# A change to a kernel

A Trainium2 kernel in raw Bass. Each change is traced through the code before it is run; then its result is given, and at the end why.

## The inputs

From the reference program:

~~~python
D_MODEL = 1024
BATCH = 1
SEQ = 512
DEPTH = 1
ATTN_HEADS = 8
ATTN_KV_HEADS = 2
ATTN_GROUP = ATTN_HEADS // ATTN_KV_HEADS
ATTN_HEAD_DIM = 64
ATTN_WIDTH = ATTN_HEADS * ATTN_HEAD_DIM
KV_WIDTH = ATTN_KV_HEADS * ATTN_HEAD_DIM
WINDOW = 128
ATTN_BLOCK = 128
HGRN_HEADS = 4
HGRN_DK = 128
HGRN_DV = 128
HGRN_WIDTH = HGRN_HEADS * HGRN_DK
HGRN_V_WIDTH = HGRN_HEADS * HGRN_DV
HGRN_CHUNK = 32
N_BRANCHES = 2
IN_WIDTH = ATTN_WIDTH + 2 * KV_WIDTH + 2 * HGRN_WIDTH + 2 * HGRN_V_WIDTH + N_BRANCHES * D_MODEL
PEER_HEADS = 8
PEER_N_KEYS = 128
PEER_N_EXPERTS = PEER_N_KEYS * PEER_N_KEYS
PEER_KEY_DIM = 128
PEER_TOPK = 16
PEER_TOKEN_BLOCK = 128
EPS = 1e-6
MASK_VALUE = -1e30
NSA_HEADS = 8
NSA_KV_GROUPS = 2
NSA_HPG = NSA_HEADS // NSA_KV_GROUPS
NSA_HEAD_DIM = 64
NSA_WIDTH = NSA_HEADS * NSA_HEAD_DIM
NSA_KV_WIDTH = NSA_KV_GROUPS * NSA_HEAD_DIM
CMP_BLOCK = 32
CMP_STRIDE = 16
CMP_HIDDEN = 128
SLC_BLOCK = 64
SLC_TOPK = 16
WINDOW_2 = 512
N_BRANCH = 3
MLA_HEADS = 8
def setup_inputs(seed=0):
    out = dict(first_inputs(seed))
    for name, value in second_inputs(seed + 1).items():
        if name != "x":
            out[name + "_2"] = value
    return out
def setup_inputs(seed=0):
    import zlib
    import numpy as np
    out = dict(_drawn_inputs(seed))
    spreads = {}
    factors = {'hgrn_lb_logits': 4.482,
     'hgrn_norm_g': 3.29,
     'norm_final_g': 2.875,
     'ada_b_2': 8.0,
     'norm_g_2': 8.0,
     'cmp_pos_2': 8.0,
     'cmp_k_w1_2': 6.258,
     'cmp_k_w2_2': 5.691,
     'q_norm_g_2': 8.0,
     'w_q_up_2': 2.933,
     'kv_norm_g_2': 8.0,
     'final_norm_g_2': 2.843}
    for name, (base, spread) in spreads.items():
        noise = np.random.default_rng([zlib.crc32(name.encode()), seed]).standard_normal(out[name].shape)
        drawn = base * np.exp(spread * noise) if base else spread * noise
        out[name] = __import__('jax').numpy.asarray(drawn.astype(out[name].dtype))
    for name, factor in factors.items():
        out[name] = (out[name] * factor).astype(out[name].dtype)
    return out
~~~

## The kernel

This version passes the check below. Parts that the changes do not touch are left out, as marked.

~~~python
from contextlib import ExitStack
import numpy as np
import concourse.bass as bass
from concourse import mybir
F32 = mybir.dt.float32
F32R = mybir.dt.float32r
BF16 = mybir.dt.bfloat16
I32 = mybir.dt.int32
U32 = mybir.dt.uint32
ALU = mybir.AluOpType
ACT = mybir.ActivationFunctionType
AX = mybir.AxisListType
P = 128
T = 512
NT = T // P
D = 1024
KD = D // P
HEADS = 8
NEG = -1e30
HG = 4
CHUNK = 32
EXP_N = 128
# ... lines 23 to 29 stand in the diff
for _n, _w in (("norm_mix_g", 8), ("hgrn_norm_g", 1), ("norm_ffn_g", 8), ("norm_final_g", 8), ("lb0", 4), ("lb1", 4),
               ("ada_b", 24), ("norm_g_2", 8), ("q_norm_g", 2), ("kv_norm_g", 1), ("final_norm_g", 8), ("c", 8)):
    VEC[_n] = (_at, _w)
    _at += _w
NVEC = _at
CST = {}
_at = 0
for _n, _w in (("ident", 128), ("mean1024", 128), ("mean128", 128), ("mean256", 128), ("hgrn_mask", 128),
               ("rot64", 128), ("rot32", 32), ("inv64", 1), ("inv32", 1), ("eps", 1), ("iota", 128), ("iota16", 16),
               ("cmp_mask", 4 * 32)):
    CST[_n] = (_at, _w)
    _at += _w
NCST = _at
CSB = {"ident": (0, 128), "causal": (128, 128), "alibi": (256, 8 * 256), "cmp_bias": (256 + 2048, 4 * 256)}
# ... lines 44 to 50 stand in the diff
    PAN[_n] = _at
    _at += _w
NPAN = _at
def program(nc, io):
    top = ExitStack()
    def sb(stack, name, shape, dt=F32):
        return stack.enter_context(nc.sbuf_tensor(name, shape, dt))
    used = set()
    def sems(stack, names):
        out = [stack.enter_context(nc.semaphore(n)) for n in names.split()]
        used.update(s.num for s in out)
        return out
    def recycle():
# ... lines 64 to 66 left out
        with nc.Block() as block:
            @block.sync
            def _(sp):
                for lo, hi in zip(starts, ends):
                    sp.sem_clear(range(lo, hi + 1))
        used.clear()
    ps = top.enter_context(nc.psum_tensor("ps", [P, 8, 512], F32))
# ... lines 74 to 78 left out
    vecs = sb(top, "vecs", [P, NVEC])
    mod = sb(top, "mod", [P, 24])
    gain2 = sb(top, "gain2", [P, KD])
# ... lines 82 to 90 left out
    class Chain:
        def __init__(self, eng, sem):
            self.eng, self.sem, self.n = eng, sem, 0
        def __call__(self, ins):
            self.n += 1
            ins.then_inc(self.sem, 1)
            self.eng.wait_ge(self.sem, self.n)
    with ExitStack() as st:
        (loaded,) = sems(st, "const_loaded")
        block = st.enter_context(nc.Block())
        @block.sync
        def _(sp):
            sp.dma_start(xT[:], io["x"]).then_inc(loaded, 16)
            sp.dma_start(vecs[:], io["vecs"]).then_inc(loaded, 16)
            sp.dma_start(cf[:], io["cf"]).then_inc(loaded, 16)
            sp.dma_start(cb[:].bitcast(mybir.dt.uint16), io["cb"]).then_inc(loaded, 16)
            sp.wait_ge(loaded, 64)
    def norm_stage(name, src, kt, mean, gain, shift=None, dst_hi=None, dst_lo=None, dst=None):
        with ExitStack() as st:
# ... lines 110 to 128 left out
            def _(pe):
                for k in range(kt):
                    pe.wait_ge(sq_ready, k + 1)
                    nc.tensor.matmul(ps[:, 0], mean, sq[:, k % 2], start=k == 0, stop=k == kt - 1).then_inc(sum_step, 1)
# ... lines 133 to 148 left out
            if dst is None:
                @block.gpsimd
                def _(pool):
                    for k in range(kt):
# ... lines 153 to 164 stand in the diff
            wlo = sb(st, name + "_wlo", [P, 2, KD, P], F32R)
            hi_ready, lo_ready, bank_ready, evac_act, evac_dve, dve, actc = sems(
                st, " ".join(f"{name}_{x}" for x in "hi_ready lo_ready bank_ready evac_act evac_dve dve act".split()))
            loaded = sems(st, " ".join(f"{name}_loaded{i}" for i in range(RING)))
            block = st.enter_context(nc.Block())
            def wait_out(eng, u):
                on = specs[u]["on"]
                eng.wait_ge(evac_act if on == "act" else evac_dve, sum(s["on"] == on for s in specs[:u + 1]))
# ... lines 173 to 187 stand in the diff
                for i in range(n + 2):
                    if i < n:
                        act.wait_ge(loaded[i % RING], 16 * (i // RING + 1))
                        if i >= 2:
                            act.wait_ge(bank_ready, last_use[i - 2] + 1)
# ... lines 193 to 199 stand in the diff
                for i in range(n):
                    pool.wait_ge(hi_ready, i + 1)
                    nc.gpsimd.tensor_tensor(wlo[:, i % 2], raw[:, i % RING], whi[:, i % 2].bitcast(F32),
                                            ALU.subtract).then_inc(lo_ready, 1)
            @block.vector
            def _(v):
                chain = Chain(v, dve)
                for u, s in enumerate(specs):
                    if s["on"] == "dve":
                        evac(v, u, chain)
# ... lines 210 to 228 stand in the diff
                    for t in tiles:
                        for x, (w, a) in enumerate(passes):
                            for k in ks:
                                weight = w[:, i % 2, k - ks[0] + s.get("w0", 0)]
                                if s["kind"] == "V":
# ... lines 234 to 241 stand in the diff
    ALLK = list(range(KD))
    act_src = (act_hi, act_lo, ALLK)
    def a_copy(dst):
        return lambda bank, chain: nc.scalar.activation(dst, bank, ACT.Copy)
    def a_func(dst, f):
# ... lines 247 to 258 stand in the diff
            scores_ready, negmax_ready, exp_ready, prob_ready, turned, copied, pv_done, unit_out, dve, sinkexp = sems(
                st, " ".join(f"{name}_{x}" for x in names))
            block = st.enter_context(nc.Block())
# ... lines 262 to 271 stand in the diff
                    u = unit_of[g]
                    un = units[u]
# ... lines 274 to 276 left out
                    bank = ps[:, 5 + u % 2]
# ... lines 278 to 280 left out
                    mm.then_inc(pv_done, 1)
                for i in range(n + 3):
                    if i < n:
# ... lines 284 to 293 left out
                        mm.then_inc(scores_ready, 1)
                    if i >= 2 and i - 2 < n:
# ... lines 296 to 299 left out
                            pe.wait_ge(copied, j - NPT + 1)
                        bank = ps[:, 3 + j % NPT]
# ... lines 302 to 309 stand in the diff
                                pv(g)
            @block.vector
            def _(v):
                chain = Chain(v, dve)
                def finish(j):
# ... lines 315 to 323 left out
                    nc.vector.tensor_scalar(pr, pr, r[:, 2:3], None, ALU.mult).then_inc(prob_ready, 1)
                done = 0
                for j in range(n + 4):
                    if j < n:
# ... lines 328 to 333 left out
                        if job["sink"] is not None:
                            chain(nc.vector.tensor_scalar(m[:, 1:2], m[:, 0:1], job["scale"], job["sink"], ALU.mult, ALU.max))
                            nc.vector.tensor_scalar(m[:, 1:2], m[:, 1:2], -1.0, None, ALU.mult).then_inc(negmax_ready, 1)
                        else:
                            nc.vector.tensor_scalar(m[:, 1:2], m[:, 0:1], -job["scale"], None, ALU.mult).then_inc(negmax_ready, 1)
                    if 1 <= j <= n:
                        finish(j - 1)
                    while done < len(units) and j >= 4 and last_job[units[done]["groups"][-1]] <= j - 4:
# ... lines 342 to 349 stand in the diff
                    job = jobs[j]
                    g = job["group"]
                    act.wait_ge(turned, j + 1)
                    if g >= 2:
                        act.wait_ge(pv_done, g - 1)
                    q, chunks = job["query"], job["n"] // P
                    c0 = job["chunk0"]
# ... lines 357 to 364 stand in the diff
                        act.wait_ge(negmax_ready, j + 1)
                        if j >= NPB:
                            act.wait_ge(turned, j - NPB + 1)
# ... lines 368 to 382 left out
    y_hi = sb(b1, "y_hi", [P, KD, T], F32R)
    y_lo = sb(b1, "y_lo", [P, KD, T], F32R)
    b1h = ExitStack()
    hq = sb(b1h, "hq", [P, HG, T])
# ... lines 387 to 392 stand in the diff
    vt = sb(b1a, "vt", [P, NT, P])
    def use(kind, on, evac, **more):
# ... lines 395 to 407 stand in the diff
        sinks = sb(st, "sinks", [P, HEADS])
        (sk,) = sems(st, "sinks_loaded")
        with nc.Block() as block:
            @block.sync
# ... lines 412 to 418 stand in the diff
            base, i = 64 * (h // 4), h % 4
            for b in range(NT):
# ... lines 421 to 424 left out
                jobs.append(dict(scores=[(qT[rows, i, b * P:(b + 1) * P], kT[rows, k0:k0 + nk], 0, nk)], n=nk,
                                 scale=0.125, bias=[(cb[:, a0:a0 + nk], 0, nk)], gate=None, sink=sinks[:, h:h + 1],
                                 group=g, query=b, chunk0=2 - nk // P))
        def window_pv():
            def pv(g, bank, pt):
# ... lines 430 to 432 left out
                for b in range(NT):
                    for c in ((1,) if b == 0 else (0, 1)):
                        kt = b - 1 + c
                        out.append((vt[:, kt, 64 * half:64 * half + 64], pt[:, c, b * P:(b + 1) * P],
# ... lines 437 to 518 stand in the diff
            for t in range(NT):
                act.wait_ge(S["o"], t + 1)
                nc.scalar.activation(hf[:, :, t * P:(t + 1) * P], ps[:, 6 + t % 2].rearrange("p (h s) -> p h s", h=HG),
# ... lines 522 to 559 stand in the diff
                if c % 4 == 0:
                    t = c // 4
# ... lines 562 to 567 left out
                    ins.then_inc(S["am"], 1)
                if c < NC_ - 1:
# ... lines 570 to 594 stand in the diff
                for h in range(HG):
                    s = slice(t * P, (t + 1) * P)
                    mm = nc.tensor.matmul(ps[:, 2 + t % 2, h * P:(h + 1) * P], kinv[:, h, s], hq[:, h, s], start=True, stop=True)
                mm.then_inc(S["a"], 1)
            def ds(c):
                t, r = c // 4, slice(CHUNK * (c % 4), CHUNK * (c % 4) + CHUNK)
                pe.wait_ge(S["tokc"], t + 1)
                if c >= 2:
                    pe.wait_ge(S["stt"], c - 1)
                for h in range(HG):
                    mm = nc.tensor.matmul(ps[:, 4 + c % 2, h * P:(h + 1) * P], tok[r, h, t], hv[r, h, t], start=True, stop=True)
                mm.then_inc(S["ds"], 1)
            def out(t):
                pe.wait_ge(S["am"], t + 1)
                if t >= 2:
                    pe.wait_ge(S["oe"], t - 1)
                pe.wait_ge(S["stt"], 4 * t + 3)
                for h in range(HG):
                    bank = ps[:, 6 + t % 2, h * P:(h + 1) * P]
                    nc.tensor.matmul(bank, hv[:, h, t], at[:, t % 2, h], start=True, stop=False, skip_group_check=True)
# ... lines 615 to 621 stand in the diff
            for c in range(NC_):
                if c < NC_ - 1:
# ... lines 624 to 628 left out
    with ExitStack() as st:
# ... lines 630 to 633 left out
        S = dict(zip(names, sems(st, " ".join("hn_" + x for x in names))))
        block = st.enter_context(nc.Block())
        @block.scalar
        def _(act):
            nc.scalar.activation(sq[:], hf[:], ACT.Square).then_inc(S["sq"], 1)
# ... lines 639 to 647 left out
        def _(pe):
            pe.wait_ge(S["sq"], 1)
            for h in range(HG):
                nc.tensor.matmul(ps[:, h], cst("mean128"), sq[:, h], start=True, stop=True).then_inc(S["mean"], 1)
# ... lines 652 to 666 left out
    with ExitStack() as st:
        ga = sb(st, "ga", [P, 2, T])
        gh = sb(st, "gh", [P, 2, T])
        part = sb(st, "part", [P, 2, T])
        m_hi = sb(st, "m_hi", [P, KD, T], F32R)
        m_lo = sb(st, "m_lo", [P, KD, T], F32R)
        specs = []
# ... lines 674 to 676 left out
            def f(bank, chain):
                chain(nc.vector.tensor_tensor(gh[:, m % 2], bank, gh[:, m % 2], ALU.mult))
                chain(nc.vector.tensor_tensor(part[:, m % 2], part[:, m % 2], gh[:, m % 2], ALU.add))
                chain(nc.vector.tensor_copy(m_hi[:, m], part[:, m % 2]))
                return nc.vector.tensor_tensor(m_lo[:, m], part[:, m % 2], m_hi[:, m].bitcast(F32), ALU.subtract)
            return f
        for m in range(KD):
            u = 4 * m
            free = [u - 5] if m >= 2 else []
            specs.append(use("T", "act", a_func(ga[:, m % 2], ACT.Sigmoid), pre=free))
            specs.append(use("T", "act", a_func(gh[:, m % 2], ACT.Sigmoid), pre=free))
# ... lines 688 to 694 stand in the diff
    recycle()
    if io["stop"] == "mix":
# ... lines 697 to 702 left out
    HP = 2 * HEADS
    with ExitStack() as st:
# ... lines 705 to 722 left out
        with ExitStack() as stq:
            NQ = 4
# ... lines 725 to 727 left out
            def scores(i):
                def f(bank):
                    if i == 0:
                        nc.tensor.wait_ge(keys_loaded, 16)
                    for t in range(NT):
                        mm = nc.tensor.matmul(bank[:, t * P:(t + 1) * P], q_ring[:, i % NQ, t * P:(t + 1) * P], keys[:, i],
                                              start=True, stop=True)
                    return mm
                return f
            def rank(i):
                return lambda bank, chain: top16(chain, NT, lambda t: bank[:, t * P:(t + 1) * P],
                                                 lambda t: val[:, t, i // 2, i % 2], lambda t: idx[:, t, i // 2, i % 2])
            with nc.Block() as block:
                @block.sync
                def _(sp):
                    sp.dma_start(keys[:], io["keys"]).then_inc(keys_loaded, 16)
            specs = []
            place = {}
            order = [("q", 0)] + [x for i in range(1, HP) for x in (("q", i), ("s", i - 1))] + [("s", HP - 1)]
            for u, x in enumerate(order):
                place[x] = u
            for kind, i in order:
                if kind == "q":
# ... lines 751 to 757 stand in the diff
            cand = sb(stq, "cand", [P, HEADS, 256])
            best = sb(stq, "best", [P, NT, HEADS, TOPK])
            pos = sb(stq, "pos", [P, HEADS, TOPK], U32)
            posh = sb(stq, "posh", [P, 2, HEADS, TOPK], U32)
            posf = sb(stq, "posf", [P, 2, HEADS * TOPK])
            onehot = sb(stq, "onehot", [P, 2, 2, HEADS, TOPK, TOPK])
# ... lines 764 to 772 stand in the diff
                def pick_sum(t):
# ... lines 774 to 779 left out
                for t in range(NT):
# ... lines 781 to 791 left out
                    ins.then_inc(S["place"], 1)
                    nc.vector.tensor_tensor(gate[:, t], best[:, t], best[:, t, :, 0:1].broadcast_to([P, HEADS, TOPK]),
                                            ALU.subtract).then_inc(S["shifted"], 1)
# ... lines 795 to 799 left out
                for t in range(NT):
# ... lines 801 to 806 stand in the diff
            @block.gpsimd
            def _(pool):
                for t in range(NT):
                    pool.wait_ge(S["place"], t + 1)
                    for a in range(2):
                        ins = nc.gpsimd.tensor_tensor(onehot[:, t % 2, a], onehot[:, t % 2, a],
                                                      idf[:, t, :, a].unsqueeze(2).broadcast_to([P, HEADS, TOPK, TOPK]), ALU.mult)
# ... lines 814 to 819 stand in the diff
            def _(pe):
                def turn(a, src):
# ... lines 822 to 827 stand in the diff
                turn(0, pick[:, 0])
                turn(1, pick[:, 1]).then_inc(S["turned"], 1)
# ... lines 830 to 833 left out
    with ExitStack() as st:
# ... lines 835 to 838 left out
        row_hot, col_hot, hot, built, copied = sems(st, "g_row_hot g_col_hot g_hot g_built g_copied")
        stored = sems(st, "g_stored0 g_stored1")
        block = st.enter_context(nc.Block())
# ... lines 842 to 899 left out
        def _(sp):
            for t in range(NT):
                sp.wait_ge(copied, (t + 1) * PER)
                sp.dma_start(gates.rearrange("c r t -> r c t")[:, :, t * P:(t + 1) * P], stage[:, t % 2]).then_inc(stored[t % 2], 16)
            for k in range(2):
                sp.wait_ge(stored[k], 16 * NT // 2)
# ... lines 906 to 908 left out
    with ExitStack() as st:
# ... lines 910 to 921 left out
        S = dict(zip(names, sems(st, " ".join("ex_" + x for x in names))))
# ... lines 923 to 925 left out
        block = st.enter_context(nc.Block())
        OB = 4
# ... lines 928 to 978 left out
        def _(pool):
            def split_v(j, k):
                pool.wait_ge(S["vhi"], j + 1)
                nc.gpsimd.tensor_tensor(vlo[:, k], vraw[:, k % GRP], vhi[:, k].bitcast(F32), ALU.subtract).then_inc(S["vlo"], 1)
            with pool.Fori(0, NG) as g:
                for k in range(GRP):
                    split_v(g * GRP + k, k)
# ... lines 986 to 1072 left out
    specs = [use("T", "act", a_copy(q2[:, i])) for i in range(4)]
    specs += [use("T", "dve", v_copy(kc2[:])), use("T", "dve", v_copy(vc2[:])), use("T", "dve", v_copy(ks2[:])),
              use("V", "dve", v_copy(merged_tiles(vs2[:]))), use("T", "dve", v_copy(kw2[:])),
              use("V", "dve", v_copy(merged_tiles(vw2[:]))), use("V", "act", a_func(merged_tiles(glt[:]), ACT.Sigmoid)),
# ... lines 1077 to 1097 left out
            def _(sp):
                sp.dma_start(posi[:], io["pos"].partition_broadcast(P)).then_inc(pl, 16)
# ... lines 1100 to 1130 left out
            def _(act):
                act.wait_ge(reduced, 1)
                nc.scalar.activation(tabs[:], ang[:], ACT.Sin).then_inc(sn, 1)
            @block.tensor
            def _(pe):
                for i, x in enumerate([q2[:, i] for i in range(4)] + [ks2[:], kw2[:]]):
                    nc.tensor.matmul(ps[:, i], cst("rot64"), x, start=True, stop=True).then_inc(rt, 1)
                nc.tensor.matmul(ps[64:96, 6], cst("rot32")[64:96], kr2[64:96], start=True, stop=True).then_inc(rt, 1)
# ... lines 1139 to 1150 left out
        ld, dve, ready, hp, hs, kv, kvc, kro, krr, scs, sub, ex, pr_, tr, trc = sems(
            st, "c_ld c_dve c_blocks c_hp c_hs c_kv c_kvc c_kro c_krr c_scs c_sub c_ex c_pr c_tr c_trc")
        with nc.Block() as block:
            @block.sync
            def _(sp):
                sp.dma_start(cpos[:], io["cpos"]).then_inc(ld, 16)
                sp.dma_start(w2[:], io["w2"]).then_inc(ld, 16)
                sp.dma_start(w1[:], io["w1"]).then_inc(ld, 16)
# ... lines 1159 to 1259 left out
            def _(sp):
                sp.dma_start(qup[:], io["qup"]).then_inc(ld, 16)
                sp.dma_start(kvup[:], io["kvup"]).then_inc(ld, 16)
            @block.gpsimd
            def _(pool):
                for h in range(HEADS):
                    nc.gpsimd.tensor_copy(km[64:96, h], kr2[64:96]).then_inc(kc_, 1)
# ... lines 1267 to 1301 left out
            def _(v):
                step = Chain(v, dve)
                r = slice(64, 96)
                for h in range(HEADS):
                    v.wait_ge(rt, h + 1)
                    nc.vector.tensor_tensor(tmp[r, h % 2], ps[r, 6 + h % 2], tabs[r, 2], ALU.mult)
                    step(nc.vector.tensor_tensor(qm[r, h], qm[r, h], tabs[r, 3], ALU.mult))
                    nc.vector.tensor_tensor(qm[r, h], qm[r, h], tmp[r, h % 2], ALU.add).then_inc(ap, 1)
    jobs, units = [], []
# ... lines 1311 to 1314 left out
        return dict(scores=[(lhs[..., q * P:(q + 1) * P], rhs[..., 0:nk], 0, nk)], n=nk, scale=scale,
                    bias=[(causal, q * P, nk)], gate=gate, sink=None, group=group, query=q, chunk0=0)
# ... lines 1317 to 1320 left out
        def f(bank, chain):
            chain(nc.vector.tensor_tensor(zz[:, u], bank, zz[:, u], ALU.mult))
            chain(nc.vector.tensor_copy(act_hi[:, u], zz[:, u]))
            return nc.vector.tensor_tensor(act_lo[:, u], zz[:, u], act_hi[:, u].bitcast(F32), ALU.subtract)
# ... lines 1325 to 1344 left out
        units.append(dict(groups=list(range(4 * i, 4 * i + 4)), pv=nsa_pv(i), evac=out_tile(i)))
# ... lines 1346 to 1353 left out
        units.append(dict(groups=[16 + 2 * i, 17 + 2 * i], pv=mla_pv, evac=out_tile(4 + i)))
    attention_stage("ca", jobs, units)
    panel_stage("o2", PAN["out2"], [
        dict(kind="T", src=act_src, on="dve",
             evac=lambda bank, chain, m=m: nc.vector.scalar_tensor_tensor(
                 out=xT[:, m], in0=bank, scalar=mod[:, 16 + m:17 + m], in1=xT[:, m], op0=ALU.mult, op1=ALU.add))
# ... lines 1360 to 1366 left out
            def _(sp):
                sp.dma_start(io["out"], xT[:]).then_inc(stored, 16)
                sp.wait_ge(stored, 16)
# ... lines 1370 to 1380 left out
    same = r[:, None] // CHUNK == r[None, :] // CHUNK
# ... lines 1382 to 1417 left out
def panels_of(w):
    return w.reshape(KD, P, -1, P).transpose(2, 1, 0, 3)
def columns(v):
    return np.asarray(v, np.float32).reshape(-1, P).T
def lay_out(a):
    f = lambda x: np.asarray(x)
    heads = [h for i in range(4) for h in (i, i + 4)]
    perm = np.concatenate([np.arange(64) + 64 * h for h in heads])
# ... lines 1426 to 1432 stand in the diff
    pan.append(panels_of(f(a["w_out"])[0]))
    pan.append(panels_of(f(a["w_peer_q"])[0]))
# ... lines 1435 to 1437 left out
    part = [w[:, o[i]:o[i + 1]] for i in range(13)]
# ... lines 1439 to 1446 left out
    vecs = np.zeros((P, NVEC), np.float32)
    lb = f(a["hgrn_lb_logits"])
# ... lines 1449 to 1473 left out
def build(nc, shapes, stop=""):
    io = {"stop": stop}
    for name, (shape, dt) in shapes.items():
        io[name] = nc.dram_tensor("in_" + name, shape, dt, kind="ExternalInput").ap()
    io["out"] = nc.dram_tensor("out_0", [P, KD, T], F32, kind="ExternalOutput").ap()
    io["gates"] = nc.dram_tensor("gates", [EXP_N, P, T], F32, kind="Internal").ap()
# ... lines 1480 to 1488 left out
~~~

## The check

Each version is built for the chip and then run in the instruction-level simulator with its race detector on. The run must end, and the outputs must be finite and agree with the reference within bounds. A version can fail by a data race, a semaphore race, a deadlock, NaN or inf, wrong values, a read of memory that it has not written, or a refusal by the build. The simulator fills memory that was never written with NaN and refuses most reads of bytes that still belong to an earlier tile.

## Change 1, to the kernel above

~~~diff
--- before.py
+++ after.py
@@ -23,7 +23,7 @@
 TOPK = 16
 NCMP = 31
 RING = 3
-NBANK = 4
+NBANK = 8
 GRP = 4
 VEC = {}
 _at = 0
@@ -44,7 +44,7 @@
 NCSB = 256 + 2048 + 1024
 PAN = {}
 _at = 0
-for _n, _w in (("q", 4), ("k", 1), ("v", 1), ("hq", 4), ("hf", 4), ("hi", 4), ("hg", 4),
+for _n, _w in (("hf", 4), ("hq", 4), ("q", 4), ("k", 1), ("v", 1), ("hi", 4), ("hg", 4),
                ("merge", 24), ("out", 8), ("peerq", 16), ("ada", 24),
                ("q2", 4), ("kc", 1), ("vc", 1), ("ks", 1), ("vs", 1), ("kw", 1), ("vw", 1), ("gl", 1), ("kr", 1),
                ("zn", 4), ("cq", 2), ("ckv", 1), ("zm", 4), ("out2", 8)):
@@ -153,12 +153,15 @@
                         pool.wait_ge(hi_ready, k + 1)
                         nc.gpsimd.tensor_tensor(dst_lo[:, k], y[:, k % 2], dst_hi[:, k].bitcast(F32),
                                                 ALU.subtract).then_inc(lo_done, 1)
-    def panel_stage(name, first, specs):
-        panel_of, n = [], 0
-        for s in specs:
-            n += not s.get("same") and s["kind"] != "X"
+    def panel_stage(name, first, specs, side_load=None):
+        panel_of, banks, order, n = [], [], {}, 0
+        for u, s in enumerate(specs):
+            n += s["kind"] in "TV" and not s.get("same")
             panel_of.append(n - 1)
-        last_use = {p: u for u, p in enumerate(panel_of) if specs[u]["kind"] != "X"}
+            banks.append(sum(x["kind"] != "N" for x in specs[:u]))
+            order[s.get("name", u)] = u
+        last_use = {p: banks[u] for u, p in enumerate(panel_of) if specs[u]["kind"] in "TV"}
+        holders = [u for u, s in enumerate(specs) if s["kind"] != "N"]
         with ExitStack() as st:
             raw = sb(st, name + "_raw", [P, RING, KD, P])
             whi = sb(st, name + "_whi", [P, 2, KD, P], F32R)
@@ -173,15 +176,18 @@
             def evac(eng, u, chain):
                 s = specs[u]
                 for w in s.get("pre", ()):
-                    wait_out(eng, w)
-                eng.wait_ge(bank_ready, u + 1)
-                s["evac"](ps[:, u % NBANK], chain).then_inc(evac_act if s["on"] == "act" else evac_dve, 1)
+                    wait_out(eng, order[w])
+                if s["kind"] != "N":
+                    eng.wait_ge(bank_ready, banks[u] + 1)
+                s["evac"](ps[:, banks[u] % NBANK], chain).then_inc(evac_act if s["on"] == "act" else evac_dve, 1)
             @block.sync
             def _(sp):
                 for i in range(n):
                     if i >= RING:
                         sp.wait_ge(lo_ready, i - RING + 1)
                     sp.dma_start(raw[:, i % RING], io["panels"][first + i]).then_inc(loaded[i % RING], 16)
+                    if i == RING - 1 and side_load:
+                        side_load(sp)
             @block.scalar
             def _(act):
                 chain = Chain(act, actc)
@@ -193,7 +199,7 @@
                             act.wait_ge(lo_ready, i - 1)
                         nc.scalar.activation(whi[:, i % 2], raw[:, i % RING], ACT.Copy).then_inc(hi_ready, 1)
                     for u, p in enumerate(panel_of):
-                        if p == i - 2 and specs[u]["on"] == "act":
+                        if i == (p + 2 if p >= 0 else 0) and specs[u]["on"] == "act":
                             evac(act, u, chain)
             @block.gpsimd
             def _(pool):
@@ -210,19 +216,19 @@
             @block.tensor
             def _(pe):
                 for u, s in enumerate(specs):
+                    if s["kind"] == "N":
+                        continue
+                    for w in s.get("after", ()):
+                        wait_out(pe, order[w])
+                    if banks[u] >= NBANK:
+                        wait_out(pe, holders[banks[u] - NBANK])
+                    bank = ps[:, banks[u] % NBANK]
+                    if s["kind"] == "X":
+                        s["pe"](bank).then_inc(bank_ready, 1)
+                        continue
                     i = panel_of[u]
-                    if s.get("after") is not None:
-                        wait_out(pe, s["after"])
-                    if s["kind"] == "X":
-                        if u >= NBANK:
-                            wait_out(pe, u - NBANK)
-                        s["pe"](ps[:, u % NBANK]).then_inc(bank_ready, 1)
-                        continue
                     pe.wait_ge(hi_ready, i + 1)
                     pe.wait_ge(lo_ready, i + 1)
-                    if u >= NBANK:
-                        wait_out(pe, u - NBANK)
-                    bank = ps[:, u % NBANK]
                     ahi, alo, ks = s["src"]
                     passes = ((whi, ahi), (whi, alo), (wlo, ahi))
                     tiles = range(NT) if s["kind"] == "V" else (0,)
@@ -234,8 +240,7 @@
                                     tok = slice(t * P, (t + 1) * P)
                                     out, lhsT, rhs = bank[:, tok], a[:, k, tok], weight
                                 else:
-                                    cols = 2 if s["kind"] == "C" else T
-                                    out, lhsT, rhs = bank[:, 0:cols], weight, a[:, k, 0:cols]
+                                    out, lhsT, rhs = bank, weight, a[:, k]
                                 mm = nc.tensor.matmul(out, lhsT, rhs, start=x == 0 and k == ks[0],
                                                       stop=x == 2 and k == ks[-1])
                     mm.then_inc(bank_ready, 1)
@@ -247,12 +252,12 @@
         return lambda bank, chain: nc.scalar.activation(dst, bank, f)
     def v_copy(dst):
         return lambda bank, chain: nc.vector.tensor_copy(dst, bank)
-    def attention_stage(name, jobs, units, side=None):
+    def attention_stage(name, jobs, units, chunks=NT):
         n = len(jobs)
         NS, NPB, NPT = 3, 3, 2
         with ExitStack() as st:
             prob = sb(st, name + "_prob", [P, NPB, T])
-            ptT = sb(st, name + "_ptT", [P, 2, NT, T])
+            ptT = sb(st, name + "_ptT", [P, 2, chunks, T])
             mx = sb(st, name + "_mx", [P, 4, 4])
             rs = sb(st, name + "_rs", [P, 4, 4])
             names = ["scores", "negmax", "expd", "prob", "turned", "copied", "pv", "unit_out", "dve", "sinkexp"]
@@ -262,10 +267,6 @@
             groups = sorted({j["group"] for j in jobs})
             last_job = {g: max(i for i, j in enumerate(jobs) if j["group"] == g) for g in groups}
             unit_of = {g: u for u, un in enumerate(units) for g in un["groups"]}
-            if side:
-                @block.sync
-                def _(sp):
-                    side["load"](sp)
             @block.tensor
             def _(pe):
                 def pv(g):
@@ -302,8 +303,6 @@
                         for c in range(job["n"] // P):
                             mm = nc.tensor.transpose(bank[:, c * P:(c + 1) * P], prob[:, j % NPB, c * P:(c + 1) * P], ident)
                         mm.then_inc(turned, 1)
-                    if side:
-                        side["step"](pe, i)
                     if i >= 3:
                         for g in groups:
                             if last_job[g] == i - 3:
@@ -342,8 +341,6 @@
                         v.wait_ge(pv_done, 1 + groups.index(units[done]["groups"][-1]))
                         units[done]["evac"](ps[:, 5 + done % 2], chain).then_inc(unit_out, 1)
                         done += 1
-                if side:
-                    side["finish"](v)
             @block.scalar
             def _(act):
                 def copy(j):
@@ -357,8 +354,6 @@
                     nc.scalar.activation(ptT[:, g % 2, c0:c0 + chunks, q * P:(q + 1) * P],
                                          ps[:, 3 + j % NPT, 0:chunks * P].rearrange("p (c q) -> p c q", c=chunks),
                                          ACT.Copy).then_inc(copied, 1)
-                if side:
-                    side["start"](act)
                 for j in range(n + 2):
                     if j < n:
                         job = jobs[j]
@@ -387,6 +382,12 @@
     hf = sb(b1h, "hf", [P, HG, T])
     hv = sb(b1h, "hv", [P, HG, NT, P])
     hg = sb(b1h, "hg", [P, HG, T])
+    kk = sb(b1h, "kk", [P, HG, T])
+    bA = sb(b1h, "bA", [P, HG, T])
+    bB = sb(b1h, "bB", [P, HG, T])
+    eb = sb(b1h, "eb", [P, HG, T])
+    kinv = sb(b1h, "kinv", [P, HG, T])
+    lbx = sb(b1h, "lbx", [P, 8, HG])
     b1a = ExitStack()
     qT = sb(b1a, "qT", [P, 4, T])
     kT = sb(b1a, "kT", [P, T])
@@ -395,13 +396,62 @@
         return dict(kind=kind, src=act_src, on=on, evac=evac, **more)
     def merged_tiles(x):
         return x.rearrange("p t d -> p (t d)")
-    specs = [use("T", "act", a_copy(qT[:, i])) for i in range(4)]
+    flat = lambda x: x[:].rearrange("p h (c s) -> p (h c) s", s=CHUNK)
+    lb0, lb1 = (vecs[:, VEC[n][0]:VEC[n][0] + HG] for n in ("lb0", "lb1"))
+    def lower_logits(_, chain):
+        chain(nc.vector.tensor_tensor(lbx[:, 0], lb0, lb1, ALU.max))
+        nc.vector.tensor_tensor(lbx[:, 1], lb0, lbx[:, 0], ALU.subtract)
+        return nc.vector.tensor_tensor(lbx[:, 2], lb1, lbx[:, 0], ALU.subtract)
+    def lower_bound(_, chain):
+        chain(nc.vector.tensor_tensor(lbx[:, 3], lbx[:, 1], lbx[:, 2], ALU.add))
+        chain(nc.vector.reciprocal(lbx[:, 4], lbx[:, 3]))
+        chain(nc.vector.tensor_tensor(lbx[:, 5], lbx[:, 1], lbx[:, 4], ALU.mult))
+        return nc.vector.tensor_scalar(lbx[:, 6], lbx[:, 5], -1.0, 1.0, ALU.mult, ALU.add)
+    def forget(_, chain):
+        for h in range(HG):
+            ins = nc.vector.tensor_scalar(bB[:, h], bA[:, h], lbx[:, 6, h:h + 1], lbx[:, 5, h:h + 1], ALU.mult, ALU.add)
+        chain(ins)
+        return nc.vector.tensor_scalar(kk[:], bB[:], -1.0, 1.0, ALU.mult, ALU.add)
+    def running_sum(_, chain):
+        src, dst = bA, bB
+        for s in (1, 2, 4, 8, 16):
+            nc.vector.tensor_copy(flat(dst)[:, :, 0:s], flat(src)[:, :, 0:s])
+            ins = nc.vector.tensor_tensor(flat(dst)[:, :, s:], flat(src)[:, :, s:], flat(src)[:, :, :CHUNK - s], ALU.add)
+            if s < 16:
+                chain(ins)
+            src, dst = dst, src
+        return ins
+    def to_last(_, chain):
+        last = flat(bB)[:, :, CHUNK - 1:CHUNK].broadcast_to([P, HG * T // CHUNK, CHUNK])
+        return nc.vector.tensor_tensor(flat(bA), last, flat(bB), ALU.subtract)
+    def both_exps(_, chain):
+        nc.scalar.activation(eb[:], bB[:], ACT.Exp)
+        return nc.scalar.activation(kinv[:], bB[:], ACT.Exp, scale=-1.0)
+    def decayed(_, chain):
+        nc.vector.tensor_tensor(hq[:], hq[:], eb[:], ALU.mult)
+        return nc.vector.tensor_tensor(kinv[:], kinv[:], kk[:], ALU.mult)
+    def own(name, on, evac, *pre):
+        return dict(kind="N", name=name, on=on, evac=evac, pre=pre)
+    specs = [own("lb logits", "dve", lower_logits),
+             own("lb exps", "act", lambda _, c: nc.scalar.activation(lbx[:, 1:3], lbx[:, 1:3], ACT.Exp), "lb logits"),
+             own("lb", "dve", lower_bound, "lb exps")]
+    specs += [use("T", "act", a_func(bA[:, i], ACT.Sigmoid), name=f"sigmoid {i}") for i in range(4)]
+    specs += [use("T", "act", a_func(hq[:, i], ACT.Silu), name=f"hq {i}") for i in range(4)]
+    specs += [own("f", "dve", forget, "sigmoid 3")]
+    specs += [use("T", "act", a_copy(qT[:, i])) for i in range(2)]
+    specs += [own("log f", "act", lambda _, c: nc.scalar.activation(bA[:], bB[:], ACT.Ln), "f")]
+    specs += [own("b", "dve", running_sum, "log f")]
+    specs += [use("T", "act", a_copy(qT[:, i])) for i in range(2, 4)]
     specs += [use("T", "dve", v_copy(kT[:])), use("V", "dve", v_copy(merged_tiles(vt[:])))]
-    specs += [use("T", "act", a_func(hq[:, i], ACT.Silu)) for i in range(4)]
-    specs += [use("T", "dve", v_copy(hf[:, i])) for i in range(4)]
-    specs += [use("V", "dve", v_copy(merged_tiles(hv[:, i]))) for i in range(4)]
+    specs += [own("b last - b", "dve", to_last)]
+    specs += [use("V", "dve", v_copy(merged_tiles(hv[:, i]))) for i in range(2)]
+    specs += [own("exps", "act", both_exps, "b"),
+              own("exp last", "act", lambda _, c: nc.scalar.activation(bA[:], bA[:], ACT.Exp), "b last - b")]
+    specs += [use("V", "dve", v_copy(merged_tiles(hv[:, i]))) for i in range(2, 4)]
+    specs += [own("q and k decayed", "dve", decayed, "exps", "hq 3"),
+              own("k to last", "dve", lambda _, c: nc.vector.tensor_tensor(kk[:], kk[:], bA[:], ALU.mult), "exp last")]
     specs += [use("T", "act", a_func(hg[:, i], ACT.Silu)) for i in range(4)]
-    panel_stage("in1", PAN["q"], specs)
+    panel_stage("in1", PAN["hf"], specs)
     if io["stop"] == "in1":
         return
     with ExitStack() as st:
@@ -412,7 +462,7 @@
             def _(sp):
                 sp.dma_start(sinks[:], io["sinks"].partition_broadcast(P)).then_inc(sk, 16)
                 sp.wait_ge(sk, 16)
-        yat = sb(st, "yat", [P, 4, T])
+        yat = sb(st, "yat", [P, T])
         jobs, units = [], []
         order = [h for i in range(4) for h in (i, i + 4)]
         for g, h in enumerate(order):
@@ -437,82 +487,29 @@
                                     bank[rows, b * P:(b + 1) * P], c == (1 if b == 0 else 0), c == 1))
                 return out
             return pv
+        def out_parts(i):
+            def f(bank, chain):
+                chain(nc.vector.tensor_copy(yat[:], bank))
+                chain(nc.vector.tensor_copy(y_hi[:, i], yat[:]))
+                return nc.vector.tensor_tensor(y_lo[:, i], yat[:], y_hi[:, i].bitcast(F32), ALU.subtract)
+            return f
         for i in range(4):
-            units.append(dict(groups=[2 * i, 2 * i + 1], pv=window_pv(),
-                              evac=lambda bank, chain, i=i: nc.vector.tensor_copy(yat[:, i], bank)))
-        c_act = sb(st, "c_act", [P, KD])
-        ada_w = sb(st, "ada_w", [P, RING, KD, P])
-        c_ready, ada_done, ada_out = sems(st, "c_ready ada_done ada_out")
-        ada_loaded = sems(st, " ".join(f"ada_loaded{i}" for i in range(RING)))
-        def ada_load(sp):
-            for i in range(24):
-                if i >= RING:
-                    sp.wait_ge(ada_done, i - RING + 1)
-                sp.dma_start(ada_w[:, i % RING], io["panels"][PAN["ada"] + i]).then_inc(ada_loaded[i % RING], 16)
-        def ada_start(act):
-            a = VEC["c"][0]
-            nc.scalar.activation(c_act[:], vecs[:, a:a + KD], ACT.Silu).then_inc(c_ready, 1)
-        def ada_step(pe, i):
-            if i >= 24:
-                return
-            if i == 0:
-                pe.wait_ge(c_ready, 1)
-            pe.wait_ge(ada_loaded[i % RING], 16 * (i // RING + 1))
-            for k in range(KD):
-                mm = nc.tensor.matmul(ps[:, 7, i:i + 1], ada_w[:, i % RING, k], c_act[:, k:k + 1], start=k == 0, stop=k == KD - 1)
-            mm.then_inc(ada_done, 1)
-        def ada_finish(v):
-            v.wait_ge(ada_done, 24)
-            a, b = VEC["ada_b"][0], VEC["norm_g_2"][0]
-            nc.vector.tensor_tensor(mod[:], ps[:, 7, 0:24], vecs[:, a:a + 24], ALU.add).then_inc(ada_out, 1)
-            v.wait_ge(ada_out, 1)
-            nc.vector.tensor_scalar(gain2[:], mod[:, 8:16], 1.0, None, ALU.add).then_inc(ada_out, 1)
-            v.wait_ge(ada_out, 2)
-            nc.vector.tensor_tensor(gain2[:], gain2[:], vecs[:, b:b + KD], ALU.mult)
-        attention_stage("wa", jobs, units, dict(load=ada_load, start=ada_start, step=ada_step, finish=ada_finish))
-        hs, ls = sems(st, "wa_hi wa_lo")
-        with nc.Block() as block:
-            @block.scalar
-            def _(act):
-                for i in range(4):
-                    nc.scalar.activation(y_hi[:, i], yat[:, i], ACT.Copy).then_inc(hs, 1)
-            @block.vector
-            def _(v):
-                for i in range(4):
-                    v.wait_ge(hs, i + 1)
-                    nc.vector.tensor_tensor(y_lo[:, i], yat[:, i], y_hi[:, i].bitcast(F32), ALU.subtract).then_inc(ls, 1)
+            units.append(dict(groups=[2 * i, 2 * i + 1], pv=window_pv(), evac=out_parts(i)))
+        attention_stage("wa", jobs, units, 2)
     b1a.close()
     if io["stop"] == "wa":
         return
     NC_ = T // CHUNK
     with ExitStack() as st:
-        kk = sb(st, "kk", [P, HG, T])
-        bA = sb(st, "bA", [P, HG, T])
-        bB = sb(st, "bB", [P, HG, T])
         tok = sb(st, "kdec_tok", [P, HG, NT, P])
-        state = sb(st, "state", [P, NC_, HG, P])
+        NST = 8
+        state = sb(st, "state", [P, NST, HG, P])
         at = sb(st, "hgrn_a", [P, 2, HG, P])
-        lbx = sb(st, "lbx", [P, 8, HG])
-        eb = sb(st, "eb", [P, HG, T])
-        kinv = sb(st, "kinv", [P, HG, T])
-        d_ = [0]
-        names = ("lb e0 f lf b eb e1 e2 kd turned tokc a am ds stt o oe dve actc zero kinvr").split()
+        names = ("turned tokc a am ds stt o oe zero").split()
         S = dict(zip(names, sems(st, " ".join("hg_" + x for x in names))))
         block = st.enter_context(nc.Block())
-        flat = lambda x: x[:].rearrange("p h (c s) -> p (h c) s", s=CHUNK)
-        lb0, lb1 = (vecs[:, VEC[n][0]:VEC[n][0] + HG] for n in ("lb0", "lb1"))
         @block.scalar
         def _(act):
-            act.wait_ge(S["lb"], 1)
-            nc.scalar.activation(lbx[:, 1:3], lbx[:, 1:3], ACT.Exp).then_inc(S["e0"], 1)
-            nc.scalar.activation(bA[:], hf[:], ACT.Sigmoid).then_inc(S["e0"], 1)
-            act.wait_ge(S["f"], 1)
-            nc.scalar.activation(bA[:], bB[:], ACT.Ln).then_inc(S["lf"], 1)
-            act.wait_ge(S["b"], 1)
-            nc.scalar.activation(eb[:], bB[:], ACT.Exp).then_inc(S["eb"], 1)
-            nc.scalar.activation(kinv[:], bB[:], ACT.Exp, scale=-1.0).then_inc(S["eb"], 1)
-            act.wait_ge(S["e1"], 1)
-            nc.scalar.activation(bA[:], bA[:], ACT.Exp).then_inc(S["e2"], 1)
             for t in range(NT):
                 act.wait_ge(S["turned"], t + 1)
                 nc.scalar.activation(tok[:, :, t], ps[:, t % 2].rearrange("p (h d) -> p h d", h=HG), ACT.Copy).then_inc(S["tokc"], 1)
@@ -522,38 +519,7 @@
                                      ACT.Copy).then_inc(S["oe"], 1)
         @block.vector
         def _(v):
-            step = Chain(v, S["dve"])
             nc.vector.memset(at[:], 0.0).then_inc(S["zero"], 1)
-            step(nc.vector.tensor_tensor(lbx[:, 0], lb0, lb1, ALU.max))
-            step(nc.vector.tensor_tensor(lbx[:, 1], lb0, lbx[:, 0], ALU.subtract))
-            nc.vector.tensor_tensor(lbx[:, 2], lb1, lbx[:, 0], ALU.subtract).then_inc(S["lb"], 1)
-            v.wait_ge(S["e0"], 2)
-            step(nc.vector.tensor_tensor(lbx[:, 3], lbx[:, 1], lbx[:, 2], ALU.add))
-            step(nc.vector.reciprocal(lbx[:, 4], lbx[:, 3]))
-            step(nc.vector.tensor_tensor(lbx[:, 5], lbx[:, 1], lbx[:, 4], ALU.mult))
-            step(nc.vector.tensor_scalar(lbx[:, 6], lbx[:, 5], -1.0, 1.0, ALU.mult, ALU.add))
-            for h in range(HG):
-                ins = nc.vector.tensor_scalar(bB[:, h], bA[:, h], lbx[:, 6, h:h + 1], lbx[:, 5, h:h + 1], ALU.mult, ALU.add)
-            step(ins)
-            nc.vector.tensor_scalar(kk[:], bB[:], -1.0, 1.0, ALU.mult, ALU.add).then_inc(S["f"], 1)
-            v.wait_ge(S["f"], 1)
-            v.wait_ge(S["lf"], 1)
-            src, dst = bA, bB
-            for s in (1, 2, 4, 8, 16):
-                nc.vector.tensor_copy(flat(dst)[:, :, 0:s], flat(src)[:, :, 0:s])
-                ins = nc.vector.tensor_tensor(flat(dst)[:, :, s:], flat(src)[:, :, s:], flat(src)[:, :, :CHUNK - s], ALU.add)
-                if s < 16:
-                    step(ins)
-                src, dst = dst, src
-            ins.then_inc(S["b"], 1)
-            v.wait_ge(S["b"], 1)
-            last = flat(bB)[:, :, CHUNK - 1:CHUNK].broadcast_to([P, HG * NC_, CHUNK])
-            nc.vector.tensor_tensor(flat(bA), last, flat(bB), ALU.subtract).then_inc(S["e1"], 1)
-            v.wait_ge(S["eb"], 2)
-            nc.vector.tensor_tensor(hq[:], hq[:], eb[:], ALU.mult).then_inc(S["kinvr"], 1)
-            nc.vector.tensor_tensor(kinv[:], kinv[:], kk[:], ALU.mult).then_inc(S["kinvr"], 1)
-            v.wait_ge(S["e2"], 1)
-            nc.vector.tensor_tensor(kk[:], kk[:], bA[:], ALU.mult).then_inc(S["kd"], 1)
             v.wait_ge(S["zero"], 1)
             na = 0
             for c in range(NC_):
@@ -570,25 +536,25 @@
                     v.wait_ge(S["ds"], c + 1)
                     if c >= 1:
                         v.wait_ge(S["stt"], c)
+                    if (c + 1) % 4 == 0 and c + 1 >= NST:
+                        v.wait_ge(S["o"], (c + 1 - NST) // 4 + 1)
                     for h in range(HG):
                         d = ps[:, 4 + c % 2, h * P:(h + 1) * P]
                         if c == 0:
                             ins = nc.vector.tensor_copy(state[:, 1, h], d)
                         else:
                             ins = nc.vector.scalar_tensor_tensor(
-                                out=state[:, c + 1, h], in0=state[:, c, h],
+                                out=state[:, (c + 1) % NST, h], in0=state[:, c % NST, h],
                                 scalar=eb[:, h, c * CHUNK + CHUNK - 1:(c + 1) * CHUNK], in1=d, op0=ALU.mult, op1=ALU.add)
                     ins.then_inc(S["stt"], 1)
         @block.tensor
         def _(pe):
-            pe.wait_ge(S["kd"], 1)
             for t in range(NT):
                 if t >= 2:
                     pe.wait_ge(S["tokc"], t - 1)
                 for h in range(HG):
                     mm = nc.tensor.transpose(ps[:, t % 2, h * P:(h + 1) * P], kk[:, h, t * P:(t + 1) * P], ident)
                 mm.then_inc(S["turned"], 1)
-            pe.wait_ge(S["kinvr"], 2)
             def amat(t):
                 if t >= 2:
                     pe.wait_ge(S["am"], t - 1)
@@ -615,7 +581,7 @@
                     for c in range(4 * t, 4 * t + 4):
                         if c:
                             s = slice(CHUNK * (c % 4), CHUNK * (c % 4) + CHUNK)
-                            mm = nc.tensor.matmul(bank[:, s], state[:, c, h], hq[:, h, c * CHUNK:(c + 1) * CHUNK],
+                            mm = nc.tensor.matmul(bank[:, s], state[:, c % NST, h], hq[:, h, c * CHUNK:(c + 1) * CHUNK],
                                                   start=False, stop=c % 4 == 3, skip_group_check=True)
                 mm.then_inc(S["o"], 1)
             amat(0)
@@ -688,7 +654,7 @@
             specs.append(dict(kind="T", src=(y_hi, y_lo, [0, 1, 2, 3]), on="dve", evac=merge_a(m), pre=[u + 1]))
             specs.append(dict(kind="T", src=(y_hi, y_lo, [4, 5, 6, 7]), w0=4, on="dve", evac=merge_h(m), pre=[u + 1], same=True))
         for m in range(KD):
-            specs.append(dict(kind="T", src=(m_hi, m_lo, ALLK), on="dve", after=31,
+            specs.append(dict(kind="T", src=(m_hi, m_lo, ALLK), on="dve", after=[31],
                               evac=lambda bank, chain, m=m: nc.vector.tensor_tensor(xT[:, m], bank, xT[:, m], ALU.add)))
         panel_stage("mg", PAN["merge"], specs)
     b1.close()
@@ -751,7 +717,7 @@
                     pre = [place["s", i - NQ]] if i >= NQ else []
                     specs.append(use("T", "act", a_copy(q_ring[:, i % NQ]), pre=pre))
                 else:
-                    specs.append(dict(kind="X", pe=scores(i), on="dve", evac=rank(i), after=place["q", i]))
+                    specs.append(dict(kind="X", pe=scores(i), on="dve", evac=rank(i), after=[place["q", i]]))
             panel_stage("pq", PAN["peerq"], specs)
         with ExitStack() as stq:
             idf = sb(stq, "idf", [P, NT, HEADS, 2, TOPK])
@@ -764,9 +730,19 @@
             pick = sb(stq, "pick", [P, 2, NT, HEADS * TOPK])
             gate = sb(stq, "gate", [P, NT, HEADS, TOPK])
             gsum = sb(stq, "gsum", [P, NT, HEADS])
+            c_act = sb(stq, "c_act", [P, KD])
+            ada_w = sb(stq, "ada_w", [P, RING, KD, P])
+            c_ready, ada_done, ada_out = sems(stq, "c_ready ada_done ada_out")
+            ada_loaded = sems(stq, " ".join(f"ada_loaded{i}" for i in range(RING)))
             names = "dve place eq picked shifted expd gates turned".split()
             S = dict(zip(names, sems(stq, " ".join("tk_" + x for x in names))))
             block = stq.enter_context(nc.Block())
+            @block.sync
+            def _(sp):
+                for i in range(24):
+                    if i >= RING:
+                        sp.wait_ge(ada_done, i - RING + 1)
+                    sp.dma_start(ada_w[:, i % RING], io["panels"][PAN["ada"] + i]).then_inc(ada_loaded[i % RING], 16)
             @block.vector
             def _(v):
                 step = Chain(v, S["dve"])
@@ -801,6 +777,11 @@
                     ins = nc.vector.tensor_tensor(gate[:, t], gate[:, t], gsum[:, t].unsqueeze(2).broadcast_to([P, HEADS, TOPK]), ALU.mult)
                 ins.then_inc(S["gates"], 1)
                 pick_sum(NT - 1)
+                v.wait_ge(ada_done, 24)
+                a, b = VEC["ada_b"][0], VEC["norm_g_2"][0]
+                step(nc.vector.tensor_tensor(mod[:], ps[:, 7, 0:24], vecs[:, a:a + 24], ALU.add))
+                step(nc.vector.tensor_scalar(gain2[:], mod[:, 8:16], 1.0, None, ALU.add))
+                nc.vector.tensor_tensor(gain2[:], gain2[:], vecs[:, b:b + KD], ALU.mult)
                 v.wait_ge(S["turned"], 1)
                 for a, dst in enumerate((i1T, i2T, gT)):
                     nc.vector.tensor_copy(dst[:], ps[:, 4 + a])
@@ -814,6 +795,8 @@
                     ins.then_inc(S["eq"], 1)
             @block.scalar
             def _(act):
+                a = VEC["c"][0]
+                nc.scalar.activation(c_act[:], vecs[:, a:a + KD], ACT.Silu).then_inc(c_ready, 1)
                 act.wait_ge(S["shifted"], NT)
                 nc.scalar.activation(gate[:], gate[:], ACT.Exp).then_inc(S["expd"], 1)
             @block.tensor
@@ -822,6 +805,13 @@
                     for t in range(NT):
                         mm = nc.tensor.transpose(ps[:, 4 + a, t * P:(t + 1) * P], src[:, t], ident)
                     return mm
+                pe.wait_ge(c_ready, 1)
+                for i in range(24):
+                    pe.wait_ge(ada_loaded[i % RING], 16 * (i // RING + 1))
+                    for k in range(KD):
+                        mm = nc.tensor.matmul(ps[:, 7, i:i + 1], ada_w[:, i % RING, k], c_act[:, k:k + 1],
+                                              start=k == 0, stop=k == KD - 1)
+                    mm.then_inc(ada_done, 1)
                 pe.wait_ge(S["gates"], 1)
                 turn(2, gate[:].rearrange("p t h k -> p t (h k)"))
                 pe.wait_ge(S["picked"], NT)
@@ -1426,7 +1416,7 @@
     w = f(a["w_in"])[0]
     o = np.cumsum([0, 512, 128, 128, 512, 512, 512, 512, 1024, 1024])
     part = [w[:, o[i]:o[i + 1]] for i in range(9)]
-    pan = [panels_of(part[0][:, perm])] + [panels_of(part[i]) for i in (1, 2, 3, 4, 5, 6)]
+    pan = [panels_of(part[4]), panels_of(part[3]), panels_of(part[0][:, perm])] + [panels_of(part[i]) for i in (1, 2, 5, 6)]
     ga, gh = panels_of(part[7]), panels_of(part[8])
     proj = panels_of(np.concatenate([f(a["w_attn_proj"])[0][perm], f(a["w_hgrn_proj"])[0]], axis=0))
     pan.append(np.stack([ga, gh, proj], axis=1).reshape(24, P, KD, P))
~~~

### Trace

1. The hunks, in order.
- `NBANK` goes 4 to 8, so panel stages use all eight PSUM banks.
- `PAN` order becomes hf, hq, q, k, v, hi, hg.
- `panel_stage`: kind "N" specs without panel or bank, `banks`, `order`, `holders`, a new `last_use`.
- `evac` and `side_load`: named `pre`, no bank wait for "N".
- Scalar loop: `p == -1` runs at `i == 0`.
- PE loop: skips "N"; `after` is a list; kind "C" is gone.
- `attention_stage`: `side` removed; `chunks` sizes `ptT`.
- `kk bA bB eb kinv lbx` move to `b1h`.
- in1 specs: the HGRN elementwise work becomes "N" specs.
- wa: `yat` is one tile, `out_parts` splits; ada removed.
- hgrn: `state` becomes a ring of `NST = 8`; many semaphores and waits removed.
- merge and peerq: `after` lists.
- Top-k: ada load, matmuls on bank 7, `mod`, `gain2`.
- Host: `pan` order.

2. Panel order. `o` gives part 3 = hq and part 4 = hf. Host order `part[4], part[3], part[0], 1, 2, 5, 6` equals PAN hf, hq, q, k, v, hi, hg, and `panel_stage("in1", PAN["hf"], specs)` uses specs in that order: four sigmoids, four hq, four qT, kT, vt, four hv, four hg. It agrees.

3. Do the counts survive "N"? `bank_ready` rises only for non-N specs, and `banks[u] + 1` counts exactly these. `wait_out` counts every spec on an engine, and `evac` increments for N too. In peerq, X specs hold banks and are counted in `banks`, as `u` counted them before. Bank 8 of the sequence waits `holders[0]`, the first spec that used bank 0. Integer keys in merge (`u - 5`, `u + 1`, 31) map to themselves through `order`. Counts hold.

4. Deadlock in in1? Scalar at i = 0 converts panel 0, then "lb exps" waits `evac_dve >= 1`, which "lb logits" gives without waiting. "f" waits sigmoid 3, evacuated by Scalar at i = 5. "log f" comes at i = 11 (p = 9) and waits "f". "exps" and "exp last" come at i = 17 (p = 15); "b last - b" stands behind kT and vt, panels 12 and 13, whose hi parts were made at i = 12 and 13. "q and k decayed" waits exps, and the last hg panels need only Scalar evacuations of older banks. No cycle.

5. Space. Named tiles at in1, bytes per partition: xT and the two act parts 49152, cb 6656, cf 4300, vecs/mod/gain2 464, y_hi/y_lo 32768, hq/hf/hv/hg 32768, the five moved tiles 40960, lbx 128, qT/kT/vt 12288, raw/whi/wlo 28672: 208156. The earlier hgrn stage held 60572 + 32768 + 32768 + 41088 + tok 8192 + state 32768 + at 4096 = 212252 and fitted, with the same unseen top-level tiles (the sizes of xT and the act parts are taken as [P, KD, T] in both sums). In1 now needs 4096 bytes less than that. New hgrn drops 16384 in `state`. Space closes.

6. Same-engine dependences among the new N specs. The Trainium skill's VectorE page states that its DRAIN does not make a same-engine read-after-write safe, naming a `[P,1]` scalar operand read stale; the hgrn code accordingly had `step(...)` around the write of `lbx[:, 6]`. Now `lower_bound` ends with `return nc.vector.tensor_scalar(lbx[:, 6], lbx[:, 5], -1.0, 1.0, ...)`. `evac` gives it an increment of `evac_dve` (to 2) and VectorE does not wait on that.

The next VectorE spec is "f". Its waits: `pre` = "sigmoid 3", that is `evac_act >= 5`; N means no bank wait. Then `nc.vector.tensor_scalar(bB[:, h], bA[:, h], lbx[:, 6, h:h + 1], lbx[:, 5, h:h + 1], ...)` reads `lbx[:, 6]`; `chain(ins)` comes after the reads.

Does the wait carry the order indirectly? Sigmoid 3 waits `bank_ready >= 4`. PE for banks 0 to 3 waits `hi_ready` and `lo_ready` only, because `banks[u] >= NBANK` is false. Scalar's only wait on VectorE before that is "lb logits", count 1. Nothing waits for `evac_dve >= 2`. The write and read of `lbx[:, 6]` are adjacent on VectorE and unordered. This one stays open as a fault. `lbx[:, 5]` is chained and safe.

7. The same question for "b last - b". `running_sum` ends in bB (A to B, B to A, A to B, B to A, A to B), its last instruction not chained (`if s < 16`). The removed code had `v.wait_ge(S["b"], 1)`. `own("b last - b", "dve", to_last)` has no `pre`. Between stand kT and vt evacuations, which wait `bank_ready` 13 and 14; PE there waits holders 4 and 5, hq specs on Scalar, and conversions at i = 12 and 13. Scalar has waited for "f" by then, and not for "b". So `to_last` reads bB with no semaphore after its write: a second unordered pair, though two copies stand between.

8. Other N pairs. `running_sum` waits "log f", which waits "f". kk's write is covered by the same route. Within `forget`, kk follows `chain`. "k to last" overwrites kk after `decayed` read it, a write after an in-order read, with no wait between them. `merge_h` reading `part` after `merge_a` has a `chain` wait between. All but the overwrite of kk close.

9. State ring. The write of slot 0 at c = 7 waits `S["o"] >= 1`, slots 1 to 3 follow in order; c = 11 waits 2, c = 15 makes no update. Chunks 1 to 3 are read by `out(0)`, so reuse is guarded. ds(9) needs `stt >= 8`, so `out(0)` must be issued before ds(9); the lines that place `out` are left out.

10. wa and top-k. `c0 = 2 - nk // P` and `chunks = 2` keep ptT indices at 0 and 1. `out_parts` chains yat and y_hi. Ada matmuls use bank 7 and the turns 4 to 6; VectorE reads bank 7 after `ada_done >= 24`, and `mod` and `gain2` are stepped before use. PE needs no VectorE result for those 24, so no hang.

11. Weighing. Layout, counts, banks, space and progress close. The missing wait between the write of `lbx[:, 6]` and its read in `forget` is unordered on every schedule and met early in in1; bB into `to_last` is met next. Stale values could also give wrong numbers, but a race detector should report the pair first. The remaining doubt is whether the detector treats adjacent VectorE instructions as ordered; the chains throughout this kernel suggest it does not. The forecast is a data race.

Verdict before the run: it fails with a data race (chance of passing: 8 in 100).

### Result

The version failed with a data race.

~~~text
RaceCondition: Single-core race (core 0)
READ(lbx) without proper synchronization with prior op WRITE(lbx) which is DVE instruction #16, but this READ is only synchronized with DVE instructions through #15.
Prior Instruction I-410 : DVE TensorScalarPtr wait:S[in1_dve]>=4 out=[dt.float32@lbx_set+24:[[32, 128], [1, 4]]] in=[dt.float32@lbx_set+20:[[32, 128], [1, 4]], -1, 1] op0=AluOpType.mult reverse0=False op1=AluOpType.add reverse1=False apply_transpose=False is_tensor_scalar_addr=False is_scalar_tensor_tensor=False is_tensor_tensor_scan=False negate_second_output=False  update:S[in1_evac_dve]++1
Current Instruction I-412 : DVE TensorScalarPtr wait:S[in1_evac_act]>=5 out=[dt.float32@bB_set:[[2048, 128], [1, 512]]] in=[dt.float32@bA_set:[[2048, 128], [1, 512]], dt.float32@lbx_set+24:[[32, 128], [1, 1]], dt.float32@lbx_set+20:[[32, 128], [1, 1]]] op0=AluOpType.mult reverse0=False op1=AluOpType.add reverse1=False apply_transpose=False is_tensor_scalar_addr=False is_scalar_tensor_tensor=False is_tensor_tensor_scan=False negate_second_output=False 
~~~

## Trying a fix

Step 6 found this fault. I-410, DVE instruction #16, writes `lbx` at +24, which is `lbx[:, 6]`, and raises `in1_evac_dve`; I-412 reads it behind `in1_evac_act` >= 5 alone, synchronized only through #15. Step 7's unordered `bB` pair needs the same kind of `pre`.

~~~diff
--- before.py
+++ after.py
@@ -438,5 +438,5 @@
     specs += [use("T", "act", a_func(bA[:, i], ACT.Sigmoid), name=f"sigmoid {i}") for i in range(4)]
     specs += [use("T", "act", a_func(hq[:, i], ACT.Silu), name=f"hq {i}") for i in range(4)]
-    specs += [own("f", "dve", forget, "sigmoid 3")]
+    specs += [own("f", "dve", forget, "sigmoid 3", "lb")]
     specs += [use("T", "act", a_copy(qT[:, i])) for i in range(2)]
     specs += [own("log f", "act", lambda _, c: nc.scalar.activation(bA[:], bB[:], ACT.Ln), "f")]
@@ -444,5 +444,5 @@
     specs += [use("T", "act", a_copy(qT[:, i])) for i in range(2, 4)]
     specs += [use("T", "dve", v_copy(kT[:])), use("V", "dve", v_copy(merged_tiles(vt[:])))]
-    specs += [own("b last - b", "dve", to_last)]
+    specs += [own("b last - b", "dve", to_last, "b")]
     specs += [use("V", "dve", v_copy(merged_tiles(hv[:, i]))) for i in range(2)]
     specs += [own("exps", "act", both_exps, "b"),
~~~

The new `pre` names make VectorE wait for `evac_dve` >= 2 before `forget` and >= 4 before `to_last`. Both counts come from its own earlier instructions, so no cycle arises, and no tile or semaphore is added. The other pairs are chained or ordered through ScalarE. The remaining risk is a second fault in later stages: the state ring rests on the left-out placement of `out`, and the ada work moved to the top-k stage has not yet been shown to run. Chance of passing: 85 in 100.

The patched version passed the check.

The run confirms both added waits together in the simulator (not run on a chip); the `"b"` wait was not tested alone. The patch cures the fault and keeps the change whole. The waits are on earlier VectorE work. One forecast clause is false: "The other pairs are chained or ordered through ScalarE". "k to last" writes `kk` after `decayed` reads it, with neither between them, in queue order only.

## Why change 1 failed

The rule is stated by the message, and the Trainium skill's VectorE page agrees: the DRAIN does not make a same-engine read-after-write safe, and a `[P,1]` scalar operand was measured stale. Before the change `step(...)` protected `lbx[:, 6]`, and `v.wait_ge(S["b"], 1)` protected `bB`.

Those measurements had no wait between the ops; here the wait for sigmoid 3 likely leaves time for the write to land, without guaranteeing it. Harm on a chip is unclear (not run).

The trace in hindsight. Step 6 decided it. One clause of step 4 is false: the last hg panels do not need only Scalar evacuations, since hg 2 and hg 3 take banks 20 and 21 of the sequence and wait for `holders[12]` and `holders[13]`, kT and vt, which VectorE evacuates. Those do not depend on hg, so its conclusion that there is no cycle stands.

Step 7's second pair, `bB` into `to_last`, was not reached by the failing run; the patched version closes it with the `pre` name `"b"`. Two VectorE copies stand between, and the VectorE page says one intervening op removed its measured stale reads.

The result settles step 11's doubt about whether the detector orders a read after the adjacent VectorE write: it does not. Step 8's write of `kk` after an in-order read was left without a wait in the patched version, and the check accepted it. Step 8 on `part` and step 9's place of `out` rested on left-out lines; the patched version passed with both as they were.

To carry over. When chained VectorE code is cut into separately scheduled pieces, check that each piece's unchained last write is waited for by the next VectorE reader; a wait on another engine's count helps only if that count depends on the write.
